# Two-layer 512-token block: gated mixing, retention, sparse and windowed attention, MLPs

A Trainium2 kernel in Tile, and a series of changes to it. Each change is traced through the code, then its result is given.

The kernel runs two layers over 512 tokens of width 1024. `Stream` brings the weights through three `wraw` slots, and every operand of the dense matmuls is split into a high and a low F32R part, so that `mm` spends three TensorEngine passes per product. Generators driven by `Weave` interleave norms, retention, the indexer and attention with the dense matmuls: each `yield` states how many tick units are to pass before the next step is traced, except that `post_chain` overrides the `yield 99` of `post_norm`. The tiles of each tag share a fixed number of slots (nine for `tp2`, eight PSUM banks for `ps`), and the semaphores between engines are generated from the tile accesses in traced order. In `attend`, masked scores go through `Exp` with the row maximum subtracted, are normalised, transposed and multiplied by the values.

## The inputs

The reference program's inputs, by name, type and shape:

~~~text
x: float32 [1, 512, 1024]
g_pre_mix: float32 [1024]
w_in: float32 [1024, 7168]
ret_decay_logit: float32 [2, 4]
sgu_ln_g: float32 [1024]
sgu_ln_b: float32 [1024]
w_spatial: float32 [4, 128, 128]
b_spatial: float32 [4, 128]
w_ret_o: float32 [1024, 1024]
w_sgu_o: float32 [1024, 1024]
w_out: float32 [1024, 1024]
g_post_mix: float32 [1024]
g_pre_ffn: float32 [1024]
w_up: float32 [1024, 5632]
conv_w: float32 [3, 5632]
conv_b: float32 [5632]
w_down: float32 [2816, 1024]
g_post_ffn: float32 [1024]
attn_norm_w_2: float32 [1, 1024]
w_in_2: float32 [1, 1024, 4168]
idx_k_norm_w_2: float32 [1, 64]
idx_k_norm_b_2: float32 [1, 64]
sinks_2: float32 [1, 8]
w_branch_a_2: float32 [1, 512, 1024]
w_branch_b_2: float32 [1, 512, 1024]
w_out_2: float32 [1, 1024, 1024]
mlp_norm_w_2: float32 [1, 1024]
w_up_2: float32 [1, 1024, 4096]
w_down_2: float32 [1, 4096, 1024]
final_norm_w_2: float32 [1024]
~~~

## The kernel

This version passes the check below.

~~~python
from contextlib import ExitStack
import concourse.bass as bass
import concourse.tile as tile
from concourse import mybir
from concourse._compat import with_exitstack
F32 = mybir.dt.float32
F32R = mybir.dt.float32r
AF = mybir.ActivationFunctionType
ALU = mybir.AluOpType
AX = mybir.AxisListType
PSUM = bass.MemoryType.PSUM
P = 128
T = 512
NT = 4
D = 1024
KD = 8
EPS = 1e-6
FF1 = 2816
NEG = -3.0e38
CUT = -3.2e38
GONE = -3.4e38
MASKED = -1.0e30
NB_RAW = 3
NB_SPLIT = 5
LEAD = 3
LAG_N, LAG_T, LAG_V = 0.5, 1, 1
SWA_EVERY = 0.75
TOP_EVERY = 0.4
ATT_EVERY = 0.7
COLS = [
    ("sgu_ln_g", 8), ("sgu_ln_b", 8),
    ("conv_w0", 44), ("conv_w1", 44), ("conv_w2", 44), ("conv_b", 44),
]
COL_OFF = {}
_o = 0
for _n, _w in COLS:
    COL_OFF[_n] = _o
    _o += _w
NCOLS = _o
ROWS = [
    ("g_pre_mix", 1024), ("g_post_mix", 1024), ("g_pre_ffn", 1024), ("g_post_ffn", 1024),
    ("attn_norm_w_2", 1024), ("mlp_norm_w_2", 1024), ("final_norm_w_2", 1024), ("b_spatial", 512),
    ("idx_k_norm_w_2", 64), ("idx_k_norm_b_2", 64), ("sinks_2", 8), ("ret_decay_logit", 8),
]
ROW_OFF = {}
_o = 0
for _n, _w in ROWS:
    ROW_OFF[_n] = (_o, _w)
    _o += _w
NROWS = _o
class Weave:
    def __init__(self):
        self.tasks = []
        self.cur = 1.0
        self.inside = False
    def spawn(self, gen, lag=0):
        t = {"gen": gen, "cd": lag, "done": False}
        self.tasks.append(t)
        return t
    def run(self, gen):
        t = self.spawn(gen)
        self._step(t)
        if not self.inside:
            t["cd"] += self.cur
        return t
    def _step(self, t):
        try:
            t["cd"] += next(t["gen"])
        except StopIteration:
            t["done"] = True
            self.tasks.remove(t)
    def tick(self, w=1.0):
        self.inside = True
        for t in list(self.tasks):
            if t["done"]:
                continue
            t["cd"] -= w
            while t["cd"] <= 1e-6 and not t["done"]:
                self._step(t)
        self.inside = False
    def finish(self, ts):
        if isinstance(ts, dict):
            ts = [ts]
        while any(not t["done"] for t in ts):
            self.tick(0.5)
@with_exitstack
def tile_kernel(
    ctx: ExitStack,
    tc: tile.TileContext,
    x_in, cols_in, rows_in, wsp_in, tabs1_in, tabs2_in,
    w_in, w_ret_o, w_sgu_o, w_out, w_up, w_down,
    w_in_2, w_branch_a_2, w_branch_b_2, w_out_2, w_up_2, w_down_2,
    out,
):
    nc = tc.nc
    ctx.enter_context(tc.manual_schedule())
    const = ctx.enter_context(tc.tile_pool(name="const", bufs=1))
    gpool = ctx.enter_context(tc.tile_pool(name="gpool", bufs=2))
    small = ctx.enter_context(tc.tile_pool(name="small", bufs=48))
    big = ctx.enter_context(tc.tile_pool(name="big", bufs=13))
    wraw = ctx.enter_context(tc.tile_pool(name="wraw", bufs=NB_RAW))
    wsplit = ctx.enter_context(tc.tile_pool(name="wsplit", bufs=NB_SPLIT))
    tp = ctx.enter_context(tc.tile_pool(name="tp", bufs=3))
    tp2 = ctx.enter_context(tc.tile_pool(name="tp2", bufs=9))
    pp = ctx.enter_context(tc.tile_pool(name="pp", bufs=8, space=PSUM))
    wv = Weave()
    def bigt(shape, name, dt=F32):
        return big.tile(shape, dt, tag="big", name=name)
    def tmp(shape, name, dt=F32):
        return tp.tile(shape, dt, tag="t4", name=name)
    def tmp2(shape, name, dt=F32):
        return tp2.tile(shape, dt, tag="t2", name=name)
    def ps(name="ps"):
        return pp.tile([P, 512], F32, tag="ps", name=name)
    def sm(w, name):
        return small.tile([P, 16], F32, tag="sm", name=name)[:, :w]
    def split(hi, lo, src, eng=None):
        nc.scalar.activation(hi, src, AF.Copy)
        (eng or nc.vector).tensor_tensor(lo, src, hi.bitcast(F32), ALU.subtract)
    plan = []
    def a_units(src, c0, nf):
        return [(src, 0, KD, c0 + f * P, P) for f in range(nf)]
    def b_units(src, c0, ncol=512):
        nk = 1024 // ncol
        return [(src, k0, min(nk, KD - k0), c0, ncol) for k0 in range(0, KD, nk)]
    def down_units(src, K):
        return [(src, k0, 2, c * 512, 512) for k0 in range(0, K, 2) for c in range(2)]
    plan += a_units(w_in, 3072, 8)
    plan += b_units(w_in, 4096) + b_units(w_in, 4608)
    plan += b_units(w_in, 0) + b_units(w_in, 512)
    plan += a_units(w_sgu_o, 0, 8)
    plan += b_units(w_in, 1024) + b_units(w_in, 1536)
    plan += a_units(w_in, 2048, 8)
    plan += a_units(w_in, 6144, 8)
    plan += a_units(w_in, 5120, 8)
    plan += a_units(w_ret_o, 0, 8)
    plan += down_units(w_out, KD)
    for f in range(22):
        plan += a_units(w_up, f * P, 1) + a_units(w_up, FF1 + f * P, 1)
    plan += down_units(w_down, 22)
    plan += b_units(w_in_2, 768, 256) + b_units(w_in_2, 1024, 328)
    plan += b_units(w_in_2, 1352) + b_units(w_in_2, 1864, 256)
    plan += b_units(w_in_2, 0) + b_units(w_in_2, 512, 256)
    plan += a_units(w_in_2, 3144, 8)
    plan += [(w_branch_b_2, 0, 4, c * 256, 256) for c in range(4)]
    plan += a_units(w_in_2, 2120, 8)
    plan += [(w_branch_a_2, 0, 4, c * 256, 256) for c in range(4)]
    plan += down_units(w_out_2, KD)
    plan += a_units(w_up_2, 0, 32)
    plan += down_units(w_down_2, 32)
    class Stream:
        def __init__(self):
            self.raw, self.ready = {}, {}
            self.n_dma = self.n_hi = self.n_split = self.n_taken = self.n_done = 0
            self.eng = nc.vector
        def pump(self, limit=NB_RAW):
            while self.n_dma < len(plan) and self.n_dma - self.n_split < limit:
                src, k0, nk, c0, ncol = plan[self.n_dma]
                t = wraw.tile([P, nk, ncol], F32, tag="wr", name="wr")
                nc.sync.dma_start(
                    out=t,
                    in_=src[k0 * P:(k0 + nk) * P, c0:c0 + ncol].rearrange("(k p) n -> p k n", p=P))
                self.raw[self.n_dma] = t
                self.n_dma += 1
        def flush(self):
            while self.n_split < self.n_hi:
                i = self.n_split
                hi, lo = self.ready[i]
                self.eng.tensor_tensor(lo, self.raw.pop(i), hi.bitcast(F32), ALU.subtract)
                self.n_split += 1
                self.pump()
        def advance(self, lead):
            self.flush()
            while (self.n_hi < self.n_dma and self.n_hi - self.n_done < NB_SPLIT
                   and self.n_hi < self.n_taken + lead):
                _, _, nk, _, ncol = plan[self.n_hi]
                hi = wsplit.tile([P, nk, ncol], F32R, tag="wh", name="wh")
                lo = wsplit.tile([P, nk, ncol], F32R, tag="wl", name="wl")
                nc.scalar.activation(hi, self.raw[self.n_hi], AF.Copy)
                self.ready[self.n_hi] = (hi, lo)
                self.n_hi += 1
        def take(self, unit):
            assert plan[self.n_taken] == unit, (self.n_taken, plan[self.n_taken][1:], unit[1:])
            i = self.n_taken
            self.n_taken += 1
            if i >= self.n_hi:
                self.advance(0)
            if i >= self.n_split:
                self.flush()
            return self.ready.pop(i)
        def done(self, n=1):
            self.n_done += n
    W = Stream()
    def tick(w=1.0):
        W.advance(LEAD)
        wv.tick(w)
    def mm(q, lhs, rhs, start, stop):
        nc.tensor.matmul(q, lhs[0], rhs[0], start=start, stop=False)
        nc.tensor.matmul(q, lhs[0], rhs[1], start=False, stop=False)
        nc.tensor.matmul(q, lhs[1], rhs[0], start=False, stop=stop)
    class Act:
        def __init__(self, name, K):
            n = (K + 3) // 4
            self.hi = [bigt([P, 4, T], name + "h", F32R) for _ in range(n)]
            self.lo = [bigt([P, 4, T], name + "l", F32R) for _ in range(n)]
        def at(self, k, a, b):
            return self.hi[k // 4][:, k % 4, a:b], self.lo[k // 4][:, k % 4, a:b]
    def wslice(u, k, a, b):
        return u[0][:, k, a:b], u[1][:, k, a:b]
    def dense_a(units, act, evac, first=0, K=KD, pend=None):
        fi = 0
        held = []
        w = K / KD
        if pend:
            wv.finish(pend[:2])
        for un in units:
            u = W.take(un)
            for f in range(un[4] // P):
                q = ps()
                if len(held) < first:
                    wv.cur = w / 2
                    for k in range(K):
                        mm(q[:, :256], wslice(u, k, f * P, (f + 1) * P), act.at(k, 0, 256),
                           k == 0, k == K - 1)
                    held.append((u, q))
                    tick(w / 2)
                    if len(held) == first:
                        wv.finish(pend)
                        for u_, q_ in held:
                            for k in range(K):
                                mm(q_[:, 256:], wslice(u_, k, 0, P), act.at(k, 256, T),
                                   k == 0, k == K - 1)
                            W.done()
                            evac(fi, q_)
                            fi += 1
                            tick(w / 2)
                    continue
                wv.cur = 0.5
                for k in range(K):
                    mm(q, wslice(u, k, f * P, (f + 1) * P), act.at(k, 0, T), k == 0, k == K - 1)
                    if k == 3 and K == 8:
                        tick(0.5)
                if f == un[4] // P - 1:
                    W.done()
                evac(fi, q)
                fi += 1
                tick(0.5)
    def dense_b(units, act, evac):
        dense_bs([(units, evac)], act, [(0, 1, 2, 3)])
    def dense_bs(chunks, act, groups, pend=None):
        us = {}
        for gi, g in enumerate(groups):
            for ci, (units, evac) in enumerate(chunks):
                qs = {}
                for i, un in enumerate(units):
                    ncol = un[4]
                    if gi == 0:
                        us[ci, i] = W.take(un)
                    wv.cur = un[2] * max(ncol, 256) / 2048
                    for t in g:
                        if i == 0:
                            qs[t] = ps()
                            if pend:
                                wv.finish(pend[t])
                        for k in range(un[2]):
                            mm(qs[t][:, :ncol], act.at(un[1] + k, t * P, (t + 1) * P),
                               wslice(us[ci, i], k, 0, ncol), un[1] + k == 0, un[1] + k == KD - 1)
                        if i == len(units) - 1:
                            evac(t, qs[t])
                        if t % 2 == 1 and t != g[-1]:
                            tick(wv.cur)
                    if gi == len(groups) - 1:
                        W.done()
                    tick(wv.cur)
    def down(src, K, act_pair, finish):
        units = down_units(src, K)
        q2 = [[ps(), ps()] for _ in range(NT)]
        n = K // 2
        tail = []
        for kp in range(n):
            a = act_pair(kp)
            for c in range(2):
                u = W.take(units[2 * kp + c])
                if kp >= n - 2:
                    tail.append((kp, c, a, u))
                    continue
                for t in range(NT):
                    for k in range(2):
                        mm(q2[t][c], a(k, t * P, (t + 1) * P), wslice(u, k, 0, 512),
                           kp == 0 and k == 0, False)
                W.done()
                wv.cur = 1.0
                tick()
        for t in range(NT):
            for c in range(2):
                for kp, c_, a, u in tail:
                    if c_ != c:
                        continue
                    for k in range(2):
                        mm(q2[t][c], a(k, t * P, (t + 1) * P), wslice(u, k, 0, 512),
                           False, kp == n - 1 and k == 1)
                if t == NT - 1:
                    W.done(2)
                tick(0.5)
                wv.cur = 0
                finish(t, c, q2[t])
    def rows(name):
        o, w = ROW_OFF[name]
        return bass.AP(tensor=rows_in.tensor, offset=rows_in.offset + o, ap=[[0, P], [1, w]])
    def gload(name, eng=None):
        t = gpool.tile([P, D], F32, tag="g", name="g")
        (eng or nc.gpsimd).dma_start(out=t, in_=rows(name))
        nc.vector.tensor_scalar(t, t, 32.0, None, op0=ALU.mult)
        return t
    def col(name, i, n=1):
        o = COL_OFF[name] + i
        return cols[:, o:o + n]
    run = wv.run
    nhalf = const.tile([P, 1], F32, name="nhalf")
    nc.vector.memset(nhalf, -0.5)
    junk = const.tile([P, D], mybir.dt.bfloat16, name="junk")
    nc.scalar.activation(junk[:, 0:1], nhalf, AF.Gelu_apprx_tanh)
    x0 = [bigt([P, 2, D], "x0") for _ in range(2)]
    def load_x(t):
        nc.sync.dma_start(out=x0[t // 2][:, t % 2, :], in_=x_in[t * P:(t + 1) * P, :])
    load_x(0)
    g_pre = gload("g_pre_mix", nc.scalar)
    cols = const.tile([P, NCOLS], F32, name="cols")
    nc.scalar.dma_start(out=cols, in_=cols_in)
    load_x(1)
    W.pump(1)
    load_x(2)
    load_x(3)
    W.pump()
    wsp = const.tile([P, 512], F32, tag="wsp", name="wsp")
    nc.sync.dma_start(out=wsp, in_=wsp_in)
    tabs1 = const.tile([P, NT, 192], F32, tag="tabs", name="tabs1")
    nc.sync.dma_start(out=tabs1, in_=tabs1_in.rearrange("(t p) c -> p t c", p=P))
    dec = const.tile([P, 8], F32, name="dec")
    nc.sync.dma_start(out=dec, in_=rows("ret_decay_logit"))
    idxn = const.tile([P, 2, 64], F32, name="idxn")
    nc.sync.dma_start(out=idxn[:, 0, :], in_=rows("idx_k_norm_w_2"))
    nc.sync.dma_start(out=idxn[:, 1, :], in_=rows("idx_k_norm_b_2"))
    sinkb = const.tile([P, 8], F32, name="sinkb")
    nc.sync.dma_start(out=sinkb, in_=rows("sinks_2"))
    ident = const.tile([P, P], F32, name="ident")
    nc.gpsimd.memset(ident, 0.0)
    nc.gpsimd.affine_select(ident, ident, [[-1, P]], ALU.not_equal, 1.0, 0, 1)
    warm = ps()
    for _ in range(14):
        nc.tensor.transpose(warm[:, :P], ident, ident)
    ones = tmp2([P, P], "ones")
    nc.vector.memset(ones, 1.0)
    rb = tmp([P, 2, 512], "rb")
    nc.gpsimd.dma_start(out=rb[:, 1, :], in_=rows("b_spatial"))
    def rpow(src, eps, name):
        r = sm(1, name)
        nc.gpsimd.tensor_scalar(r, src, eps, None, op0=ALU.add)
        nc.gpsimd.tensor_tensor(r, r, nhalf, ALU.pow)
        return r
    def rms(xt):
        ss = sm(1, "ss")
        nc.scalar.activation(junk, xt, AF.Square, accum_out=ss)
        return rpow(ss, D * EPS, "rstd")
    def norm_T(t, xt, g, dst, lag=0.5):
        r = rms(xt)
        yield lag
        xn = tmp([P, D], "xn")
        nc.vector.scalar_tensor_tensor(xn, xt, r, g, ALU.mult, ALU.mult)
        yield lag
        for half in range(2):
            q = ps()
            for i in range(4):
                k = half * 4 + i
                nc.tensor.transpose(q[:, i * P:(i + 1) * P], xn[:, k * P:(k + 1) * P], ident)
            sl = slice(t * P, (t + 1) * P)
            split(dst.hi[half][:, :, sl], dst.lo[half][:, :, sl], q.rearrange("p (a b) -> p a b", a=4))
    def transposes(q, src, n):
        for i in range(n):
            nc.tensor.transpose(q[:, i * P:(i + 1) * P], src[:, i * P:(i + 1) * P], ident)
    def rope(q, dst, H, hf, cos, sin, grouped=False):
        n = H * 2 * hf
        v = q[:, :n].rearrange("p (h s c) -> p h s c", h=H, s=2)
        ta, tb = tmp2([P, n], "rope"), tmp2([P, n], "rope")
        a, b = (i.rearrange("p (h s c) -> p h s c", h=H, s=2) for i in (ta, tb))
        nc.vector.tensor_tensor(a, v, cos[:, None, None, :].to_broadcast([P, H, 2, hf]), ALU.mult)
        for s in range(2):
            nc.vector.tensor_tensor(
                b[:, :, s, :], v[:, :, 1 - s, :],
                sin[:, s, :][:, None, :].to_broadcast([P, H, hf]), ALU.mult)
        if grouped:
            a, b = (i.rearrange("p (g j c) -> p g j c", g=2, j=4) for i in (ta, tb))
            dst = dst.rearrange("p (j g) s c -> p g j (s c)", g=2)
        nc.gpsimd.tensor_tensor(dst, a, b, ALU.add)
    def post_norm(t, q, g):
        ss = sm(2, "ss2")
        nc.scalar.activation(junk[:, :512], q[0], AF.Square, accum_out=ss[:, 0:1])
        yield 99
        nc.scalar.activation(junk[:, :512], q[1], AF.Square, accum_out=ss[:, 1:2])
        s1 = sm(1, "ss1")
        nc.gpsimd.tensor_tensor(s1, ss[:, 0:1], ss[:, 1:2], ALU.add)
        r = rpow(s1, D * EPS, "rstd2")
        y = tmp([P, D], "y")
        for c in range(2):
            sl = slice(c * 512, (c + 1) * 512)
            nc.vector.scalar_tensor_tensor(y[:, sl], q[c], r, g[:, sl], ALU.mult, ALU.mult)
            eng = (nc.gpsimd, nc.vector)[c]
            eng.tensor_tensor(xrow(t)[:, sl], xrow(t)[:, sl], y[:, sl], ALU.add)
        yield 0.5
    def post_chain(norms, t, c, q, g, g_next, dst):
        if c == 0:
            def chain():
                yield from post_norm(t, q, g)
                yield from norm_T(t, xrow(t), g_next, dst)
            norms.append(run(chain()))
        else:
            norms[t]["cd"] = 0
            wv._step(norms[t])
            norms[t]["cd"] += wv.cur
    hT = Act("hT", KD)
    norms = [run(norm_T(t, x0[t // 2][:, t % 2, :], g_pre, hT)) for t in range(2)]
    W.advance(1)
    wv.finish(norms)
    W.advance(2)
    norms += [run(norm_T(t, x0[t // 2][:, t % 2, :], g_pre, hT)) for t in range(2, NT)]
    uT = [bigt([P, 4, T], "uT") for _ in range(2)]
    dense_a(a_units(w_in, 3072, 8), hT,
            lambda f, q: nc.scalar.activation(uT[f // 4][:, f % 4, :], q, AF.Gelu_apprx_tanh),
            first=4, pend=norms)
    z = [bigt([P, 2, D], "z") for _ in range(2)]
    znorms = []
    def zrow(t):
        return z[t // 2][:, t % 2, :]
    def z_norm(t):
        st = sm(12, "bn")
        for i in range(2):
            nc.vector.bn_stats(st[:, i * 6:(i + 1) * 6], zrow(t)[:, i * 512:(i + 1) * 512])
        mv = sm(2, "mv")
        nc.vector.bn_aggr(mv, st.rearrange("p (a b) -> p a b", a=2))
        r = rpow(mv[:, 1:2], EPS, "rz")
        yield 0.5
        nc.vector.tensor_scalar(zrow(t), zrow(t), mv[:, 0:1], r, op0=ALU.subtract, op1=ALU.mult)
    state = {}
    def sgu():
        q = ps()
        nc.tensor.matmul(q, ones, wsp, start=True, stop=True)
        nc.scalar.activation(rb[:, 0, :], q, AF.Copy)
        sguT = Act("sgu", 8)
        state["sgu"] = sguT
        ad = tmp([P, 8, P], "ad")
        for ci in range(8):
            g = ci // 2
            nc.vector.scalar_tensor_tensor(
                ad[:, ci, :], rb[:, 0, g * P:(g + 1) * P], col("sgu_ln_b", ci),
                rb[:, 1, g * P:(g + 1) * P], ALU.mult, ALU.add)
        yield 9.5
        wv.finish(znorms)
        ys = []
        def sp(ci):
            split(sguT.hi[ci // 4][:, ci % 4, :], sguT.lo[ci // 4][:, ci % 4, :], ys[ci])
        for ci in range(8):
            g = ci // 2
            q = ps()
            for n in range(NT):
                nc.tensor.matmul(
                    q[:, n * P:(n + 1) * P], zrow(n)[:, ci * P:(ci + 1) * P], wsp[:, g * P:(g + 1) * P],
                    start=True, stop=True)
            y = tmp2([P, T], "sg")
            nc.vector.scalar_tensor_tensor(
                y.rearrange("p (a b) -> p a b", a=4), q.rearrange("p (a b) -> p a b", a=4),
                col("sgu_ln_g", ci), ad[:, ci, :][:, None, :].to_broadcast([P, 4, P]),
                ALU.mult, ALU.add)
            nc.gpsimd.tensor_tensor(y, uT[ci // 4][:, ci % 4, :], y, ALU.mult)
            ys.append(y)
            yield 0.5
            if ci:
                sp(ci - 1)
        sp(7)
    sgu_task = run(sgu())
    for c in range(2):
        def ev(t, q, c=c):
            nc.scalar.activation(zrow(t)[:, c * 512:(c + 1) * 512], q, AF.Gelu_apprx_tanh)
            if c == 1:
                znorms.append(run(z_norm(t)))
        dense_b(b_units(w_in, 4096 + c * 512), hT, ev)
    lg = const.tile([P, 8], F32, name="lg")
    dd = None
    def log_gamma():
        na = sm(8, "d1")
        nc.vector.tensor_scalar(na, dec, -1.0, None, op0=ALU.mult)
        nc.vector.tensor_tensor(na, na, dec, ALU.min)
        e = sm(8, "d2")
        nc.scalar.activation(e, na, AF.Exp)
        s = sm(8, "d3")
        nc.vector.tensor_scalar(s, e, 2.0, None, op0=ALU.add)
        nc.vector.reciprocal(s, s)
        nc.vector.tensor_tensor(s, s, e, ALU.mult)
        s2 = sm(8, "d4")
        nc.vector.tensor_tensor(s2, s, s, ALU.mult)
        p = sm(8, "d5")
        nc.vector.tensor_scalar(p, s2, 1.0 / 17, None, op0=ALU.mult)
        for n in (15, 13, 11, 9, 7, 5, 3):
            nc.vector.scalar_tensor_tensor(p, p, 1.0 / n, s2, ALU.add, ALU.mult)
        nc.vector.scalar_tensor_tensor(p, p, 1.0, s, ALU.add, ALU.mult)
        nc.vector.tensor_scalar(lg, dec, 0.0, None, op0=ALU.min)
        nc.vector.scalar_tensor_tensor(lg, p, -2.0, lg, ALU.mult, ALU.add)
    def decay(hd):
        dd = tmp([P, 896], "dd")
        nc.gpsimd.iota(dd, [[1, 896]], base=-384, channel_multiplier=-1,
                       allow_small_or_imprecise_dtypes=True)
        a = tmp([P, 896], "arg")
        nc.vector.tensor_scalar(a, dd, 0.0, lg[:, 4 + hd:5 + hd], op0=ALU.min, op1=ALU.mult)
        nc.vector.tensor_scalar(dd, dd, 0.0, lg[:, hd:hd + 1], op0=ALU.max, op1=ALU.mult)
        nc.vector.tensor_tensor(a, dd, a, ALU.subtract)
        nc.scalar.activation(a, a, AF.Exp)
        return a
    qT = bigt([P, 4, T], "qT")
    def ret_rope(q, t, dst):
        tb = tmp2([P, 4, 2, 64], "rq")
        rope(q, tb, 4, 64, tabs1[:, t, 0:64], tabs1[:, t, 64:192].rearrange("p (s c) -> p s c", s=2))
        yield 1
        q2 = ps()
        transposes(q2, tb.rearrange("p h s c -> p (h s c)"), 4)
        nc.scalar.activation(
            dst[:, :, t * P:(t + 1) * P], q2.rearrange("p (a b) -> p a b", a=4), AF.Copy)
    ropes = []
    dense_b(b_units(w_in, 0), hT, lambda t, q: ropes.append(run(ret_rope(q, t, qT))))
    kT = bigt([P, 4, T], "kT")
    dense_b(b_units(w_in, 512), hT, lambda t, q: ropes.append(run(ret_rope(q, t, kT))))
    wv.finish(sgu_task)
    sguT = state["sgu"]
    M = [bigt([P, 4, T], "M") for _ in range(2)]
    def m(f):
        return M[f // 4][:, f % 4, :]
    dense_a(a_units(w_sgu_o, 0, 8), sguT, lambda f, q: nc.vector.tensor_copy(m(f), q))
    v = [bigt([P, 2, D], "v") for _ in range(2)]
    for c in range(2):
        dense_b(b_units(w_in, 1024 + c * 512), hT,
                lambda t, q, c=c: nc.scalar.activation(
                    v[t // 2][:, t % 2, c * 512:(c + 1) * 512], q, AF.Copy))
    wv.finish(ropes)
    gT = [bigt([P, 4, T], "gT") for _ in range(2)]
    def gt(f):
        return gT[f // 4][:, f % 4, :]
    log_gamma()
    dense_a(a_units(w_in, 2048, 8), hT, lambda f, q: nc.scalar.activation(gt(f), q, AF.Silu))
    def retention(hd):
        U = decay(hd)
        yield 1
        sT = [tmp2([P, T], "sT") for _ in range(4)]
        for mc in range(4):
            q = ps()
            nc.tensor.matmul(q, kT[:, hd, mc * P:(mc + 1) * P], qT[:, hd, :], start=True, stop=True)
            o = 384 - 128 * mc
            nc.vector.scalar_tensor_tensor(
                sT[mc], q, float(P) ** -0.5, U[:, o:o + T], ALU.mult, ALU.mult)
        yield 1
        qs, rs, mvs = [], [], []
        for n2 in range(2):
            q = ps()
            for j in range(2):
                n = n2 * 2 + j
                for mc in range(4):
                    nc.tensor.matmul(
                        q[:, j * 256:(j + 1) * 256], sT[mc][:, n * P:(n + 1) * P],
                        v[mc // 2][:, mc % 2, hd * 256:(hd + 1) * 256], start=(mc == 0), stop=(mc == 3))
            for j in range(2):
                qq = q[:, j * 256:(j + 1) * 256]
                st = sm(6, "bnr")
                nc.vector.bn_stats(st, qq)
                mv = sm(2, "mvr")
                nc.vector.bn_aggr(mv, st[:, None, :])
                qs.append(qq)
                mvs.append(mv)
                rs.append(rpow(mv[:, 1:2], EPS, "rr"))
        yield 1
        ob = [tmp2([P, 2, 256], "ob") for _ in range(2)]
        for n in range(4):
            nc.vector.tensor_scalar(ob[n // 2][:, n % 2, :], qs[n], mvs[n][:, 0:1], rs[n],
                                    op0=ALU.subtract, op1=ALU.mult)
        yield 1
        for c in range(2):
            q = ps()
            for n in range(NT):
                nc.tensor.transpose(q[:, n * P:(n + 1) * P], ob[n // 2][:, n % 2, c * P:(c + 1) * P], ident)
            f = hd * 2 + c
            nc.vector.tensor_tensor(gt(f), q, gt(f), ALU.mult)
    rets = [wv.spawn(retention(hd), lag=1 + 3 * hd) for hd in range(4)]
    def ev(f, q):
        s = tmp2([P, T], "sig")
        nc.scalar.activation(s, q, AF.Sigmoid)
        nc.gpsimd.tensor_tensor(m(f), m(f), s, ALU.mult)
    dense_a(a_units(w_in, 6144, 8), hT, ev)
    aT = [bigt([P, 4, T], "aT")]
    dense_a(a_units(w_in, 5120, 4), hT,
            lambda f, q: nc.scalar.activation(aT[0][:, f, :], q, AF.Sigmoid))
    wv.finish(rets)
    aT.append(bigt([P, 4, T], "aT"))
    oT_ = Act("osT", 8)
    def os_split(f):
        split(oT_.hi[f // 4][:, f % 4, :], oT_.lo[f // 4][:, f % 4, :], gt(f))
    def ev(f, q):
        nc.scalar.activation(aT[1][:, f, :], q, AF.Sigmoid)
        os_split(2 * f)
        os_split(2 * f + 1)
    dense_a(a_units(w_in, 5120 + 512, 4), hT, ev)
    mT = Act("mT", 8)
    def ev(f, q):
        a = aT[f // 4][:, f % 4, :]
        nc.vector.tensor_tensor(a, a, q, ALU.mult)
        nc.vector.tensor_tensor(a, m(f), a, ALU.add)
        split(mT.hi[f // 4][:, f % 4, :], mT.lo[f // 4][:, f % 4, :], a)
    g_post = gload("g_post_mix")
    g_ffn = gload("g_pre_ffn")
    dense_a(a_units(w_ret_o, 0, 8), oT_, ev)
    xs = [bigt([P, 2, D], "xs") for _ in range(2)]
    def xrow(t):
        return xs[t // 2][:, t % 2, :]
    for t in range(NT):
        nc.gpsimd.dma_start(out=xrow(t), in_=x_in[t * P:(t + 1) * P, :])
    h2T = Act("h2T", KD)
    norms = []
    def fin(t, c, q2):
        post_chain(norms, t, c, q2, g_post, g_ffn, h2T)
    down(w_out, KD, lambda kp: lambda k, a, b: mT.at(2 * kp + k, a, b), fin)
    def lazy(get, n):
        made = {}
        def make(kp):
            if kp < n and kp not in made:
                s = bigt([P, 2, 2, T], "ls", F32R)
                for k in range(2):
                    split(s[:, 0, k, :], s[:, 1, k, :], get(2 * kp + k))
                made[kp] = lambda k, a, b: (s[:, 0, k, a:b], s[:, 1, k, a:b])
        def pair(kp):
            make(kp)
            make(kp + 1)
            return made[kp]
        pair.make = make
        return pair
    act = [bigt([P, 4, T], "act") for _ in range(6)]
    hid = {}
    lz = lazy(lambda k: act[k // 4][:, k % 4, :], 11)
    def conv(f, q):
        fa, side = f // 2, f % 2
        if side == 0:
            hid[fa] = [tmp2([P, T], "hid") for _ in range(2)]
        o = hid[fa][side]
        f = fa + 22 * side
        nc.scalar.activation(o, q, AF.Identity, bias=col("conv_b", f), scale=col("conv_w1", f))
        nc.vector.scalar_tensor_tensor(
            o[:, 1:], q[:, :T - 1], col("conv_w0", f), o[:, 1:], ALU.mult, ALU.add)
        nc.vector.scalar_tensor_tensor(
            o[:, :T - 1], q[:, 1:], col("conv_w2", f), o[:, :T - 1], ALU.mult, ALU.add)
        if side == 1:
            a, b = hid.pop(fa)
            nc.scalar.activation(a, a, AF.Gelu_apprx_tanh)
            nc.gpsimd.tensor_tensor(act[fa // 4][:, fa % 4, :], a, b, ALU.mult)
            if fa == 18:
                lz.make(0)
    units = []
    for f in range(22):
        units += a_units(w_up, f * P, 1) + a_units(w_up, FF1 + f * P, 1)
    dense_a(units, h2T, conv, first=4, pend=norms)
    g_post1 = gload("g_post_ffn")
    g_att = gload("attn_norm_w_2")
    state = {}
    norms = []
    def fin(t, c, q2):
        if t == 0 and c == 0:
            state["hT2"] = Act("hT2", KD)
        post_chain(norms, t, c, q2, g_post1, g_att, state["hT2"])
    down(w_down, 22, lz, fin)
    hT2 = state["hT2"]
    tabs2 = const.tile([P, NT, 96], F32, tag="tabs", name="tabs2")
    nc.gpsimd.dma_start(out=tabs2, in_=tabs2_in.rearrange("(t p) c -> p t c", p=P))
    causal = const.tile([P, P], F32, name="causal")
    nc.gpsimd.memset(causal, 0.0)
    nc.gpsimd.affine_select(causal, causal, [[-1, P]], ALU.is_ge, NEG, 0, 1)
    band = const.tile([P, 256], F32, name="band")
    nc.gpsimd.memset(band, 0.0)
    nc.gpsimd.affine_select(band, band, [[-1, 256]], ALU.is_ge, MASKED, 128, 1)
    nc.gpsimd.affine_select(band, band, [[1, 256]], ALU.is_gt, MASKED, 0, -1)
    iqT, bqT, aqT = None, None, None
    keys = gpool.tile([P, 2, T], F32, tag="g", name="keys")
    ikT, bkT = keys[:, 0, :], keys[:, 1, :]
    vb = gpool.tile([P, NT, P], F32, tag="g", name="vb")
    wk_t = bigt([P, 2048], "work")
    work = wk_t[:, 0:1152]
    akT = wk_t[:, 1152:1664]
    iw = wk_t[:, 1664:1696].rearrange("p (t c) -> p t c", t=NT)
    va = const.tile([P, NT, P], F32, tag="wsp", name="va")
    vab = [va, vb]
    woff = [None, 0, 256, 640]
    def cs(t):
        return tabs2[:, t, 0:32], tabs2[:, t, 32:96].rearrange("p (s c) -> p s c", s=2)
    def q_rope(q, t, dst, scale, grouped):
        n = dst.shape[1]
        tb = tmp2([P, 2 * n, 2, 32], "rq2")
        cos, sin = cs(t)
        rope(q, tb, 2 * n, 32, cos, sin, grouped)
        yield 1
        q2 = ps()
        transposes(q2, tb.rearrange("p h s c -> p (h s c)"), n)
        nc.scalar.activation(
            dst[:, :, t * P:(t + 1) * P], q2[:, :n * P].rearrange("p (a b) -> p a b", a=n), AF.Copy,
            scale=scale)
    def kv(q, t, dst, vdst):
        nc.scalar.activation(vdst[:, t, :], q[:, P:2 * P], AF.Copy)
        tb = tmp2([P, 2, 2, 32], "rk2")
        cos, sin = cs(t)
        rope(q, tb, 2, 32, cos, sin)
        yield 1
        q2 = ps()
        transposes(q2, tb.rearrange("p h s c -> p (h s c)"), 1)
        nc.vector.tensor_copy(dst[:, t * P:(t + 1) * P], q2[:, :P])
    def ikw(q, t):
        nc.vector.tensor_scalar(iw[:, t, :], q[:, 64:72], (8.0 ** -0.5) * (64.0 ** -0.5), None, op0=ALU.mult)
        st = sm(6, "bnr")
        nc.vector.bn_stats(st, q[:, :64])
        mv = sm(2, "mvr")
        nc.vector.bn_aggr(mv, st[:, None, :])
        r = rpow(mv[:, 1:2], EPS, "rr")
        kk = tmp2([P, 5, 64], "ik")
        nc.vector.tensor_scalar(kk[:, 0, :], q[:, :64], mv[:, 0:1], r, op0=ALU.subtract, op1=ALU.mult)
        nc.vector.tensor_tensor(kk[:, 0, :], kk[:, 0, :], idxn[:, 0, :], ALU.mult)
        nc.vector.tensor_tensor(kk[:, 0, :], kk[:, 0, :], idxn[:, 1, :], ALU.add)
        cos, sin = cs(t)
        v = kk[:, 0, :].rearrange("p (s c) -> p s c", s=2)
        a = kk[:, 1, :].rearrange("p (s c) -> p s c", s=2)
        b = kk[:, 2, :].rearrange("p (s c) -> p s c", s=2)
        nc.vector.tensor_tensor(a, v, cos[:, None, :].to_broadcast([P, 2, 32]), ALU.mult)
        for s in range(2):
            nc.vector.tensor_tensor(b[:, s, :], v[:, 1 - s, :], sin[:, s, :], ALU.mult)
        nc.vector.tensor_tensor(
            kk[:, 3:5, :], kk[:, 1:2, :].to_broadcast([P, 2, 64]),
            kk[:, 2:3, :].to_broadcast([P, 2, 64]), ALU.add)
        yield 2
        q2 = ps()
        transposes(q2, kk[:, 3:5, :].rearrange("p a b -> p (a b)"), 1)
        nc.vector.tensor_copy(ikT[:, t * P:(t + 1) * P], q2[:, :P])
    def indexer(t):
        n = (t + 1) * P
        d = t * P
        wk = work[:, woff[t]:woff[t] + n]
        for hd in range(8):
            q = ps()
            lo = (hd % 2) * 64
            nc.tensor.matmul(q[:, :n], iqT[lo:lo + 64, hd // 2, t * P:(t + 1) * P], ikT[lo:lo + 64, :n],
                             start=True, stop=True)
            s = tmp2([P, T], "relu")
            nc.scalar.activation(s[:, :n], q[:, :n], AF.Relu)
            wt = iw[:, t, hd:hd + 1]
            if hd == 0:
                nc.vector.tensor_scalar(wk[:, :d], s[:, :d], wt, None, op0=ALU.mult)
                nc.vector.scalar_tensor_tensor(wk[:, d:], s[:, d:n], wt, causal, ALU.mult, ALU.add)
            else:
                nc.vector.scalar_tensor_tensor(wk, s[:, :n], wt, wk, ALU.mult, ALU.add)
            if hd % 2 == 1:
                yield 0.5
    kept = {0}
    def top_keys(t):
        wk = work[:, woff[t]:woff[t] + (t + 1) * P]
        for rnd in range(16):
            m8 = sm(8, "m8")
            nc.vector.max(m8, wk)
            nc.vector.match_replace(wk, m8, wk, GONE)
            yield TOP_EVERY
        nc.vector.tensor_scalar(wk, wk, CUT, MASKED, op0=ALU.is_gt, op1=ALU.mult)
        kept.add(t)
    def attend(br, t, j, put):
        g = j // 2
        qT, kT = ((aqT, akT), (bqT, bkT))[br]
        k0 = 0 if br == 0 else max(0, t - 1)
        nk = t + 1 - k0
        n = nk * P
        if br == 0:
            mask = band[:, P:] if t == 0 else work[:, woff[t]:woff[t] + n]
        else:
            mask = band[:, 256 - n:]
        if n > 256:
            pr = [tmp2([P, T], "pr") for _ in range(2)]
        else:
            pp_ = tmp2([P, 2, 256], "pr")
            pr = [pp_[:, i, :] for i in range(2)]
        mx = sm(2, "mx")
        for i in range(2):
            hd = 2 * j + i
            q = ps()
            lo = (hd // 4) * 64
            nc.tensor.matmul(q[:, :n], qT[lo:lo + 64, hd % 4, t * P:(t + 1) * P],
                             kT[lo:lo + 64, k0 * P:k0 * P + n], start=True, stop=True)
            nc.vector.tensor_tensor_reduce(
                pr[i][:, :n], q[:, :n], mask, 1.0, -3.0e38, ALU.add, ALU.max, mx[:, i:i + 1])
        if br == 1:
            nc.vector.tensor_tensor(mx, mx, sinkb[:, 2 * j:2 * j + 2], ALU.max)
        nm = sm(2, "nm")
        nc.vector.tensor_scalar(nm, mx, -1.0, None, op0=ALU.mult)
        sums = sm(2, "sums")
        for i in range(2):
            nc.scalar.activation(pr[i][:, :n], pr[i][:, :n], AF.Exp, bias=nm[:, i:i + 1],
                                 accum_out=sums[:, i:i + 1])
        if br == 1:
            es = sm(2, "es")
            nc.vector.tensor_tensor(es, sinkb[:, 2 * j:2 * j + 2], nm, ALU.add)
            nc.scalar.activation(es, es, AF.Exp)
        yield LAG_N
        if br == 1:
            nc.vector.tensor_tensor(sums, sums, es, ALU.add)
        rs = sm(2, "rs")
        nc.vector.reciprocal(rs, sums)
        for i in range(2):
            nc.scalar.activation(pr[i][:, :n], pr[i][:, :n], AF.Copy, scale=rs[:, i:i + 1])
        yield LAG_T
        pT = {}
        for b0 in range(0, nk, 2):
            nb = min(2, nk - b0)
            q = ps()
            for b in range(nb):
                for i in range(2):
                    s = (b * 2 + i) * P
                    nc.tensor.transpose(q[:, s:s + P], pr[i][:, (b0 + b) * P:(b0 + b + 1) * P], ident)
            o = tmp2([P, 2, 2, P], "pT")
            nc.scalar.activation(o[:, :nb].rearrange("p b i t -> p (b i t)"), q[:, :nb * 2 * P], AF.Copy)
            for b in range(nb):
                pT[b0 + b] = o[:, b]
        yield LAG_V
        q = ps()
        for i in range(2):
            for b in range(nk):
                nc.tensor.matmul(q[i * 64:(i + 1) * 64, :P], vab[br][:, k0 + b, g * 64:(g + 1) * 64],
                                 pT[b][:, i, :], start=(b == 0), stop=(b == nk - 1))
        put(j, t * P, (t + 1) * P, q[:, :P])
    class Branch:
        def __init__(self):
            self.hi, self.lo = bigt([P, 4, T], "obh", F32R), bigt([P, 4, T], "obl", F32R)
        def at(self, k, a, b):
            return self.hi[:, k, a:b], self.lo[:, k, a:b]
    def stagger(gens, every, ready=None):
        live = []
        for i, g_ in enumerate(gens):
            while ready and not ready(i):
                yield 0.5
            live.append(run(g_))
            yield every
        while any(not t["done"] for t in live):
            yield 0.5
    done = {"iq": [], "ik": [], "bq": [], "bk": [], "aq": [], "ak": []}
    iqT = bigt([P, 4, T], "iqT")
    def ev0(t, q):
        done["iq"].append(run(q_rope(q, t, iqT[:, 0:2, :], 1.0, False)))
    def ev1(t, q):
        done["iq"].append(run(q_rope(q, t, iqT[:, 2:4, :], 1.0, False)))
        done["ik"].append(run(ikw(q[:, 256:], t)))
    dense_bs([(b_units(w_in_2, 768, 256), ev0), (b_units(w_in_2, 1024, 328), ev1)], hT2,
             [(0, 1), (2, 3)], norms)
    bqT = bigt([P, 4, T], "bqT")
    def are(*names):
        return all(t["done"] for n in names for t in done[n])
    def index_all():
        while not are("iq", "ik"):
            yield 0.5
        for t in range(1, NT):
            yield from indexer(t)
        for t in range(1, NT):
            yield from top_keys(t)
    idx_task = wv.spawn(index_all())
    W.eng = nc.gpsimd
    dense_b(b_units(w_in_2, 1352), hT2,
            lambda t, q: done["bq"].append(run(q_rope(q, t, bqT, 0.125, True))))
    dense_b(b_units(w_in_2, 1864, 256), hT2,
            lambda t, q: done["bk"].append(run(kv(q, t, bkT, vab[1]))))
    aqT = bigt([P, 4, T], "aqT")
    wv.finish(done["bk"])
    ob = Branch()
    swa = wv.spawn(stagger(
        [attend(1, t, j, lambda j, a, b, q: split(ob.hi[:, j, a:b], ob.lo[:, j, a:b], q))
         for j in range(4) for t in range(NT)], SWA_EVERY))
    dense_b(b_units(w_in_2, 0), hT2,
            lambda t, q: done["aq"].append(run(q_rope(q, t, aqT, 0.125, True))))
    dense_b(b_units(w_in_2, 512, 256), hT2,
            lambda t, q: done["ak"].append(run(kv(q, t, akT, vab[0]))))
    def br_units(src):
        return [(src, 0, 4, c * 256, 256) for c in range(4)]
    Y = [bigt([P, 4, T], "Y") for _ in range(2)]
    def y(f):
        return Y[f // 4][:, f % 4, :]
    def gate(dst):
        def ev(f, q):
            nc.scalar.activation(dst[f // 4][:, f % 4, :], q, AF.Copy)
            if f % 4 == 3:
                nc.scalar.activation(dst[f // 4], dst[f // 4], AF.Sigmoid)
        return ev
    dense_a(a_units(w_in_2, 3144, 8), hT2, gate(Y))
    wv.finish([swa])
    oaT = bigt([P, 4, T], "oaT")
    att = wv.spawn(stagger(
        [attend(0, t, j, lambda j, a, b, q: nc.vector.tensor_copy(oaT[:, j, a:b], q))
         for t in range(NT) for j in range(4)], ATT_EVERY, lambda i: are("aq", "ak") and i // 4 in kept))
    dense_a(br_units(w_branch_b_2), ob, lambda f, q: nc.vector.tensor_tensor(y(f), y(f), q, ALU.mult), K=4)
    Ya = [bigt([P, 4, T], "Ya") for _ in range(2)]
    def ya(f):
        return Ya[f // 4][:, f % 4, :]
    dense_a(a_units(w_in_2, 2120, 8), hT2, gate(Ya))
    W.eng = nc.vector
    wv.finish([att, idx_task])
    oa = Branch()
    for j in range(4):
        split(oa.hi[:, j, :], oa.lo[:, j, :], oaT[:, j, :])
    state = {}
    def ev(f, q):
        if f % 4 == 0:
            state[f // 4] = bigt([P, 4, T], "mh", F32R), bigt([P, 4, T], "ml", F32R)
        nc.vector.tensor_tensor(ya(f), ya(f), q, ALU.mult)
        nc.gpsimd.tensor_tensor(ya(f), ya(f), y(f), ALU.add)
        h_, l_ = state[f // 4]
        split(h_[:, f % 4, :], l_[:, f % 4, :], ya(f))
    g_mlp = gload("mlp_norm_w_2")
    g_fin = gload("final_norm_w_2")
    dense_a(br_units(w_branch_a_2), oa, ev, K=4)
    def mix_pair(kp):
        h_, l_ = state[kp // 2]
        o = 2 * (kp % 2)
        return lambda k, a, b: (h_[:, o + k, a:b], l_[:, o + k, a:b])
    h3T = Act("h3T", KD)
    norms = []
    def fin(t, c, q2):
        sl = slice(c * 512, (c + 1) * 512)
        nc.vector.tensor_tensor(xrow(t)[:, sl], xrow(t)[:, sl], q2[c], ALU.add)
        if c:
            norms.append(run(norm_T(t, xrow(t), g_mlp, h3T)))
    down(w_out_2, KD, mix_pair, fin)
    u2 = []
    def u2at(k):
        return u2[k // 4][:, k % 4, :] if k < 28 else u2[7 + k - 28]
    def relu2(f, q):
        if f < 28 and f % 4 == 0:
            u2.append(bigt([P, 4, T], "u2"))
        elif f >= 28:
            u2.append(tmp2([P, T], "u2"))
        s = tmp2([P, T], "r2")
        nc.scalar.activation(s, q, AF.Relu)
        (nc.vector if f % 2 else nc.gpsimd).tensor_tensor(u2at(f), s, s, ALU.mult)
    dense_a(a_units(w_up_2, 0, 32), h3T, relu2, first=4, pend=norms)
    ssq = {}
    def fin(t, c, q2):
        sl = slice(c * 512, (c + 1) * 512)
        xt = xrow(t)[:, sl]
        if c == 0:
            ssq[t] = sm(2, "ss2")
        ss = ssq[t]
        nc.vector.tensor_tensor(xt, xt, q2[c], ALU.add)
        nc.scalar.activation(junk[:, :512], xt, AF.Square, accum_out=ss[:, c:c + 1])
        if c == 0:
            return
        s1 = sm(1, "ss1")
        nc.gpsimd.tensor_tensor(s1, ss[:, 0:1], ss[:, 1:2], ALU.add)
        r = rpow(s1, D * EPS, "rstd")
        o = tmp([P, D], "o")
        for c in range(2):
            sl = slice(c * 512, (c + 1) * 512)
            nc.vector.scalar_tensor_tensor(o[:, sl], xrow(t)[:, sl], r, g_fin[:, sl], ALU.mult, ALU.mult)
            (nc.sync, nc.scalar)[c].dma_start(out=out[t * P:(t + 1) * P, sl], in_=o[:, sl])
    down(w_down_2, 32, lazy(u2at, 16), fin)
_WEIGHTS = ["w_in", "w_ret_o", "w_sgu_o", "w_out", "w_up", "w_down",
            "w_in_2", "w_branch_a_2", "w_branch_b_2", "w_out_2", "w_up_2", "w_down_2"]
def _tables(dim):
    import numpy as np
    half = dim // 2
    inv = np.float32(1.0) / (np.float32(10000.0) ** (np.arange(half, dtype=np.float32) / np.float32(half)))
    ang = np.arange(T, dtype=np.float32)[:, None] * inv.astype(np.float32)[None, :]
    c, s = np.cos(ang).astype(np.float32), np.sin(ang).astype(np.float32)
    return np.ascontiguousarray(np.concatenate([c, -s, s], axis=1))
def kernel(**inputs):
    import numpy as np
    import concourse.bacc as _bacc
    import concourse.tile as _tile
    from concourse.bass_utils import run_bass_kernel_spmd as _run
    a = {k: np.asarray(v) for k, v in inputs.items()}
    a["conv_w0"], a["conv_w1"], a["conv_w2"] = a["conv_w"][0], a["conv_w"][1], a["conv_w"][2]
    cols = np.concatenate([a[n].reshape(w, P).T for n, w in COLS], axis=1)
    rows = np.concatenate([a[n].reshape(1, -1) for n, w in ROWS], axis=1)
    wsp = a["w_spatial"].transpose(2, 0, 1).reshape(P, 512)
    feed = [("x", a["x"].reshape(T, D)), ("cols", cols), ("rows", rows), ("wsp", wsp),
            ("tabs1", _tables(128)), ("tabs2", _tables(64))]
    for n in _WEIGHTS:
        w = a[n]
        feed.append((n, w.reshape(w.shape[-2:])))
    nc = _bacc.Bacc("TRN2", target_bir_lowering=False, num_devices=1)
    arrays, args = {}, []
    for name, v in feed:
        v = np.ascontiguousarray(v)
        arrays[f"in_{name}_dram"] = v
        args.append(nc.dram_tensor(f"in_{name}_dram", v.shape, mybir.dt.from_np(v.dtype),
                                   kind="ExternalInput").ap())
    args.append(nc.dram_tensor("out_0_dram", (T, D), mybir.dt.float32, kind="ExternalOutput").ap())
    with _tile.TileContext(nc) as tc:
        tile_kernel(tc, *args)
    r = _run(nc, [arrays], core_ids=[0])
    return r.results[0]["out_0_dram"].reshape(1, T, D)
~~~

## The check

Each version is built for the chip and then run in the instruction-level simulator with its race detector on. The run must end, and the outputs must be finite and agree with the reference within bounds. A version can fail by a data race (a PSUM bank conflict among them), a semaphore race, a deadlock, NaN or inf, wrong values, a read of memory that it has not written, or a refusal by the build. The simulator fills memory that was never written with NaN and refuses most reads of bytes that still belong to an earlier tile. Tile gives a tile its slot at its first write; tiles of one tag take their slots in the order in which the code first writes them, while other ready work may be reordered; a deadlock over slots is found when the kernel is built.

## Change 1, to the kernel above

~~~diff
--- before.py
+++ after.py
@@ -891,11 +891,11 @@
                 nc.scalar.activation(dst[f // 4], dst[f // 4], AF.Sigmoid)
         return ev
     dense_a(a_units(w_in_2, 3144, 8), hT2, gate(Y))
-    wv.finish([swa])
+    wv.finish([swa] + done["aq"] + done["ak"])
     oaT = bigt([P, 4, T], "oaT")
     att = wv.spawn(stagger(
         [attend(0, t, j, lambda j, a, b, q: nc.vector.tensor_copy(oaT[:, j, a:b], q))
-         for t in range(NT) for j in range(4)], ATT_EVERY, lambda i: are("aq", "ak") and i // 4 in kept))
+         for t in range(NT) for j in range(4)], ATT_EVERY))
     dense_a(br_units(w_branch_b_2), ob, lambda f, q: nc.vector.tensor_tensor(y(f), y(f), q, ALU.mult), K=4)
     Ya = [bigt([P, 4, T], "Ya") for _ in range(2)]
     def ya(f):
~~~

The change finishes the tasks in `done["aq"]` and `done["ak"]` before spawning `att`, and calls `stagger` without its `ready` test. Two things are to be checked: whether `aqT`, `akT` and `vab[0]` are fully written before the first `attend(0, ...)` reads them, and whether each `attend(0, t, j, ...)` with `t` above zero reads `work` only after `top_keys(t)` has issued its final mask write.

Both `dense_b` callbacks append one task per `t`, so `done["aq"]` and `done["ak"]` hold four tasks each. `q_rope` writes `aqT` in its last step; `kv` writes `vab[0]` in its first and `akT` in its last. `wv.finish` ticks until all eight are done, so these writes are traced before `att` exists, and the generated read-after-write waits hold every `attend(0, ...)` behind them.

Count tick units from the spawn of `index_all`. It starts at 2, after the last `ikw` passes `yield 2`. The `indexer` runs cost 3 × 4 × 0.5 = 6, and each `top_keys` costs 16 × 0.4 = 6.4, so the mask writes for `t` = 1, 2, 3 fall due at 14.4, 20.8 and 27.2.

Before `att` pass 6 units (`bq`, `bk`), 1 (`wv.finish(done["bk"])`), 6 (`aq`, `ak`) and 8 (`gate(Y)`), 21 in all before any tick of the changed `wv.finish`. At 0.7 each, indices 4, 8 and 12 start no earlier than 23.8, 26.6 and 29.4. With ticks of 0.5, each mask write is traced before its first reader.

Verdict: it passes the check.

Result: the version passed the check.

## Change 2, to the kernel above

This one passes the check and is taken as given; later changes start from it.

~~~diff
--- before.py
+++ after.py
@@ -23,7 +23,7 @@
 NB_RAW = 3
 NB_SPLIT = 5
 LEAD = 3
-LAG_N, LAG_T, LAG_V = 0.5, 1, 1
+LAG_N, LAG_T, LAG_V, LAG_O = 0.5, 1, 1, 0.5
 SWA_EVERY = 0.75
 TOP_EVERY = 0.4
 ATT_EVERY = 0.7
~~~

## Change 3, on top of change 2

~~~diff
--- before.py
+++ after.py
@@ -827,8 +827,15 @@
         q = ps()
         for i in range(2):
             for b in range(nk):
-                nc.tensor.matmul(q[i * 64:(i + 1) * 64, :P], vab[br][:, k0 + b, g * 64:(g + 1) * 64],
-                                 pT[b][:, i, :], start=(b == 0), stop=(b == nk - 1))
+                nc.tensor.matmul(q[:, i * 64:(i + 1) * 64], pT[b][:, i, :],
+                                 vab[br][:, k0 + b, g * 64:(g + 1) * 64], start=(b == 0), stop=(b == nk - 1))
+        o = pT[0][:, 0, :]
+        nc.vector.tensor_tensor(
+            o.rearrange("p (i c) -> p i c", i=2), q[:, :P].rearrange("p (i c) -> p i c", i=2),
+            rs[:, :, None].to_broadcast([P, 2, 64]), ALU.mult)
+        yield LAG_O
+        q = ps()
+        nc.tensor.transpose(q[:, :P], o, ident)
         put(j, t * P, (t + 1) * P, q[:, :P])
     class Branch:
         def __init__(self):
~~~

The change makes `attend` compute its output with queries on partitions, multiply it by `rs` into `o`, and transpose `o` back before `put`. Two things are to be checked: whether each head's output is multiplied by its reciprocal sum exactly once between `Exp` and `put`, and whether the nine `tp2` slots suffice with `pT[0]` held across `LAG_O` as the storage of `o`.

After `LAG_N`, `rs` is the reciprocal of `sums`, and the loop below it still runs `nc.scalar.activation(pr[i][:, :n], pr[i][:, :n], AF.Copy, scale=rs[:, i:i + 1])`. The transposes therefore copy normalised rows into `pT`, and the new matmuls put a finished softmax average into `q[:, i * 64:(i + 1) * 64]`. The added `tensor_tensor` then multiplies by `rs[:, :, None].to_broadcast([P, 2, 64])`. Each head meets its reciprocal twice. The row maximum is subtracted before `Exp`, so the sums start at 1 and grow with every live key; a row whose sum is 10 leaves ten times too small.

`o` is a view of `pT[0]` and takes no slot. When branch-0 index 15 starts, 14 and 13 hold `pr` pairs, 12 holds two `pT` tiles and 11 keeps `pT[0]` once its TensorEngine matmuls drop the other: with the new pair, nine of nine. The slots suffice.

Past `put`, both branch results are projected, gated and added into `xrow`. No line there restores the lost factor, so the output is wrong.

Verdict: it gives wrong values.

Result: the version gave wrong values.

~~~text
output 0 (1, 512, 1024): relative error 7.184e-02 (under 2e-2 is asked for); farthest at (0, 322, 237): 10.00743293762207 for 14.989997863769531
~~~

## Change 4, on top of change 2

~~~diff
--- before.py
+++ after.py
@@ -808,8 +808,6 @@
             nc.vector.tensor_tensor(sums, sums, es, ALU.add)
         rs = sm(2, "rs")
         nc.vector.reciprocal(rs, sums)
-        for i in range(2):
-            nc.scalar.activation(pr[i][:, :n], pr[i][:, :n], AF.Copy, scale=rs[:, i:i + 1])
         yield LAG_T
         pT = {}
         for b0 in range(0, nk, 2):
@@ -827,8 +825,15 @@
         q = ps()
         for i in range(2):
             for b in range(nk):
-                nc.tensor.matmul(q[i * 64:(i + 1) * 64, :P], vab[br][:, k0 + b, g * 64:(g + 1) * 64],
-                                 pT[b][:, i, :], start=(b == 0), stop=(b == nk - 1))
+                nc.tensor.matmul(q[:, i * 64:(i + 1) * 64], pT[b][:, i, :],
+                                 vab[br][:, k0 + b, g * 64:(g + 1) * 64], start=(b == 0), stop=(b == nk - 1))
+        o = pT[0][:, 0, :]
+        nc.vector.tensor_tensor(
+            o.rearrange("p (i c) -> p i c", i=2), q[:, :P].rearrange("p (i c) -> p i c", i=2),
+            rs[:, :, None].to_broadcast([P, 2, 64]), ALU.mult)
+        yield LAG_O
+        q = ps()
+        nc.tensor.transpose(q[:, :P], o, ident)
         put(j, t * P, (t + 1) * P, q[:, :P])
     class Branch:
         def __init__(self):
~~~

The change drops the scaling of `pr` by `rs`, computes the output with queries on partitions, scales it by `rs` into `o`, and transposes `o` before `put`. Two things are to be checked: whether the nine `tp2` slots suffice with `pT[0]` held across `LAG_O` as the storage of `o`, and whether `rs` scales each head's columns once, by the sum of the same query row.

`o` is `pT[0][:, 0, :]`, so it takes no slot and only keeps that tile until the transpose after `LAG_O`. A branch-0 attend with `t` of 2 or 3 holds its `pr` pair, then two `pT` tiles. When index 15 starts, 14 and 13 hold `pr` pairs, 12 two `pT` tiles, and 11 is at its matmuls. Those need no vector write and drop its second tile: 4 + 2 + 1 + 2 = 9 of 9; index 12 meets the same count. In branch 1, four attends hold one tile each beside six rope tiles; the tenth slot comes from the oldest `pT`, whose transpose needs an `o` already written.

`pT[b][:, i, :]` is now stationary, so head `i` fills columns `i * 64:(i + 1) * 64` on its query's partition. `Exp` accumulated `sums[:, i:i + 1]` on that partition, and the `Copy` scaling is gone, so `rs` applies once. Head 1's `start` clears written-bits, not data, as the Trainium skill's PSUM page states, and head 0 is finished. The transpose restores the layout for `put`.

Verdict: it passes the check.

Result: the version passed the check.

## Change 5, on top of change 2

~~~diff
--- before.py
+++ after.py
@@ -808,8 +808,6 @@
             nc.vector.tensor_tensor(sums, sums, es, ALU.add)
         rs = sm(2, "rs")
         nc.vector.reciprocal(rs, sums)
-        for i in range(2):
-            nc.scalar.activation(pr[i][:, :n], pr[i][:, :n], AF.Copy, scale=rs[:, i:i + 1])
         yield LAG_T
         pT = {}
         for b0 in range(0, nk, 2):
~~~

The change removes from `attend` the two activations that multiply `pr` by `rs`, leaving the reciprocal and the later steps as they are. Two things are to be checked: whether the transposes of `pr` are ordered after the `Exp` activations that write it, and whether the values passed to `put` are divided by the softmax sums somewhere between `Exp` and their use.

The two `Exp` activations write `pr[i][:, :n]` in the first step of `attend`. The transposes that read `pr` are traced two yields later, after `LAG_N` and `LAG_T`. With the two `Copy` activations gone, `Exp` is the last writer of each `pr` tile, so the read-after-write wait of each transpose falls on it. The order holds, and the transposes read complete exponentials.

`sums` collects the row totals through `accum_out`, with `es` added for branch 1, and `nc.vector.reciprocal(rs, sums)` still runs. After that line nothing reads `rs`. The transposes move raw exponentials into `q`, an `AF.Copy` without a scale moves them to `pT`, and the matmuls sum them against `vab[br]`. `put` then only splits or copies the product.

The maximum is subtracted before `Exp`, so each row total is at least 1 and grows with every live key; a row totalling 10 leaves `attend` ten times too large. Both branches are then projected, gated and added into `xrow` with no division by that total, so wrong values reach `out`.

Verdict: it gives wrong values.

Result: the version gave wrong values.

~~~text
output 0 (1, 512, 1024): relative error 1.091e-01 (under 2e-2 is asked for); farthest at (0, 322, 693): -12.051981925964355 for -4.452111721038818
~~~
